# A change to a kernel

A Trainium2 kernel in raw Bass. Each change is traced through the code before it is run; then its result is given, and at the end why.

## The inputs

From the reference program:

~~~python
D_MODEL = 1024
BATCH = 1
SEQ = 2048
DEPTH = 1
HEAD_DIM = 64
ATTN_WIDTH = D_MODEL // 2
N_HEADS = ATTN_WIDTH // HEAD_DIM
N_KV_HEADS = 2
KV_GROUP = N_HEADS // N_KV_HEADS
KV_WIDTH = N_KV_HEADS * HEAD_DIM
WINDOW = 128
ATTN_BLOCK = 128
ROPE_THETA = 10000.0
NEG_INF = -1e30
LRU_WIDTH = D_MODEL - ATTN_WIDTH
LRU_BLOCKS = 8
LRU_BLOCK_DIM = LRU_WIDTH // LRU_BLOCKS
CONV_WIDTH = 4
LRU_C = 8.0
MIX_WIDTH = ATTN_WIDTH + LRU_WIDTH
IN_WIDTH = ATTN_WIDTH + 2 * KV_WIDTH + 2 * LRU_WIDTH
N_EXPERTS = 64
TOP_K = 8
N_GROUPS = 8
TOPK_GROUPS = 4
D_EXPERT = D_MODEL // 4
ROUTED_SCALE = 2.5
MOE_BLOCK = 128
ALPHA = (2.0 * DEPTH) ** 0.25
BETA = (8.0 * DEPTH) ** -0.25
NORM_EPS = 1e-5
kernel_name = "hymba_swa_rglru_moe_deepnorm"
_drawn_inputs = setup_inputs
def setup_inputs(seed: int = 0) -> dict:
    key = jax.random.key(seed)
    ks = jax.random.split(key, 32)
    L = DEPTH
    f32 = jnp.float32
    def nrm(k, shape, scale):
        return jax.random.normal(k, shape, f32) * scale
    u = jax.random.uniform(ks[8], (L, LRU_WIDTH), f32, minval=0.9, maxval=0.999)
    s = u ** (1.0 / LRU_C)
    lam = jnp.log(s) - jnp.log1p(-s)
    return {
        "x": nrm(ks[0], (BATCH, SEQ, D_MODEL), 1.0),
        "w_in": nrm(ks[1], (L, D_MODEL, IN_WIDTH), D_MODEL ** -0.5),
        "conv_w": nrm(ks[2], (L, CONV_WIDTH, LRU_WIDTH), CONV_WIDTH ** -0.5),
        "conv_b": nrm(ks[3], (L, LRU_WIDTH), 0.02),
        "w_rg": nrm(ks[4], (L, LRU_BLOCKS, LRU_BLOCK_DIM, LRU_BLOCK_DIM), LRU_BLOCK_DIM ** -0.5),
        "b_rg": nrm(ks[5], (L, LRU_WIDTH), 0.02),
        "w_ig": nrm(ks[6], (L, LRU_BLOCKS, LRU_BLOCK_DIM, LRU_BLOCK_DIM), LRU_BLOCK_DIM ** -0.5),
        "b_ig": nrm(ks[7], (L, LRU_WIDTH), 0.02),
        "lam": lam,
        "sinks": nrm(ks[9], (L, N_HEADS), 0.5),
        "g_attn": 1.0 + nrm(ks[10], (L, ATTN_WIDTH), 0.02),
        "g_lru": 1.0 + nrm(ks[11], (L, LRU_WIDTH), 0.02),
        "w_out": nrm(ks[12], (L, MIX_WIDTH, D_MODEL), MIX_WIDTH ** -0.5 * BETA),
        "ln1_g": 1.0 + nrm(ks[13], (L, D_MODEL), 0.02),
        "ln1_b": nrm(ks[14], (L, D_MODEL), 0.02),
        "w_router": nrm(ks[15], (L, D_MODEL, N_EXPERTS), D_MODEL ** -0.5),
        "e_bias": nrm(ks[16], (L, N_EXPERTS), 0.01),
        "w_gate": nrm(ks[17], (L, N_EXPERTS, D_MODEL, D_EXPERT), D_MODEL ** -0.5),
        "w_up": nrm(ks[18], (L, N_EXPERTS, D_MODEL, D_EXPERT), D_MODEL ** -0.5),
        "w_down": nrm(ks[19], (L, N_EXPERTS, D_EXPERT, D_MODEL), D_EXPERT ** -0.5 * BETA),
        "ws_gate": nrm(ks[20], (L, D_MODEL, D_EXPERT), D_MODEL ** -0.5),
        "ws_up": nrm(ks[21], (L, D_MODEL, D_EXPERT), D_MODEL ** -0.5),
        "ws_down": nrm(ks[22], (L, D_EXPERT, D_MODEL), D_EXPERT ** -0.5 * BETA),
        "ln2_g": 1.0 + nrm(ks[23], (L, D_MODEL), 0.02),
        "ln2_b": nrm(ks[24], (L, D_MODEL), 0.02),
    }
def setup_inputs(seed=0):
    import zlib
    import numpy as np
    out = dict(_drawn_inputs(seed))
    spreads = {}
    factors = {'b_rg': 4.924, 'b_ig': 4.215, 'sinks': 4.88, 'ln2_g': 2.912, 'ln2_b': 2.849}
    for name, (base, spread) in spreads.items():
        noise = np.random.default_rng([zlib.crc32(name.encode()), seed]).standard_normal(out[name].shape)
        drawn = base * np.exp(spread * noise) if base else spread * noise
        out[name] = __import__('jax').numpy.asarray(drawn.astype(out[name].dtype))
    for name, factor in factors.items():
        out[name] = (out[name] * factor).astype(out[name].dtype)
    return out
~~~

## The kernel

This version passes the check below. Parts that the changes do not touch are left out, as marked.

~~~python
from contextlib import ExitStack
import numpy as np
import concourse.bass as bass
from concourse import mybir
P = 128
D = 1024
SEQ = 2048
TILES = SEQ // P
KC = D // P
HD = 64
HEADS = 8
KVH = 2
# ... lines 13 to 21 left out
EXPERTS = 64
TOP_K = 8
EGROUPS = 8
EG_SIZE = EXPERTS // EGROUPS
TOPK_GROUPS = 4
FE = 256
ROUTED_SCALE = 2.5
BLOCKS = SEQ * TOP_K // P + EXPERTS
ROW_W = D + EXPERTS
ROWS = SEQ + P
ALPHA = 2.0 ** 0.25
EPS = 1e-5
NEG = -1e30
# ... lines 35 to 46 left out
AX = mybir.AxisListType
class Marks:
    def __init__(self, sem, per_turn, lead=0):
        self.sem, self.per_turn, self.lead = sem, per_turn, lead
    def wait(self, eng, turn, count):
        eng.wait_ge(self.sem, turn * self.per_turn + (count + self.lead))
def carry_wait(eng, passed):
    eng.sem_inc(passed, 1)
class Bank:
    def __init__(self, ctx, nc, name, shape, uses, sem, lead=0):
        self.tile = ctx.enter_context(nc.psum_tensor(name, shape, F))
        self.full = Marks(sem(name + "_full").sem, uses, lead)
        self.done = Marks(sem(name + "_done").sem, uses, lead)
# ... lines 60 to 67 left out
def bcast(ap, axis, n):
    pairs = [list(x) for x in ap.ap]
    pairs.insert(axis, [0, n])
    return bass.AP(tensor=ap.tensor, offset=ap.offset, ap=pairs)
def mixer(nc, passed, x, w_in, conv_w, conv_b, w_rg, b_rg, w_ig, b_ig, lam, sinks, g_attn, g_lru,
          ident_h, cos_h, sin_h, mask_h, maskf_h, mixed, ssa, ssl):
    spent = []
    with ExitStack() as ctx:
        def sb(name, shape, dt=F):
            return ctx.enter_context(nc.sbuf_tensor(name, shape, dt))
        def sem(name, per_turn=1):
            spent.append(nc.alloc_semaphore(name=name))
            return Marks(spent[-1], per_turn)
# ... lines 81 to 89 left out
        wr = sb("wr", [P, LC, P])
        wi = sb("wi", [P, LC, P])
        ident = sb("ident", [P, P])
# ... lines 93 to 95 left out
        low = sb("low", [P, P], I32)
# ... lines 97 to 100 left out
        sp = sb("sp", [P, 8, LC])
        nsink = sb("nsink", [P, HEADS])
        first = sb("first", [P, GROUPS])
# ... lines 104 to 111 left out
        V = sb("V", [P, GROUP + 1, P])
        S = sb("S", [P, HEADS, P])
# ... lines 114 to 117 left out
        mx, nm, ds, es, den, dtot, rden = (small[:, i, :] for i in range(7))
# ... lines 119 to 130 left out
        last = GROUP - 1
# ... lines 132 to 135 left out
        psT = [Bank(ctx, nc, f"psT{i}", [P, 8, P], 8, sem, GROUP // 2) for i in range(2)]
# ... lines 137 to 141 left out
        consts_in = sem("consts_in", 0)
# ... lines 143 to 165 left out
        ring = sem("ring", 2)
# ... lines 167 to 204 left out
            def load_x(t, g):
                b, u = T[f"x{t}"]
                b.wait_full(sp_, g, u)
                carry_wait(sp_, passed)
                with sp_.If(g < GROUPS - 1):
                    row = nc.s_assert_within(((g + 2) & (GROUPS - 1)) * GT + t * P, 0, SEQ - P,
                                             skip_runtime_bounds_check_because="the group's number is masked")
                    sp_.dma_start(xs[t][:], x[0, bass.ds(row, P), :]).then_inc(x_in[t].sem, 16)
                with sp_.Else():
                    sp_.nop()
# ... lines 215 to 666 left out
class Step:
    def __init__(self, turn, k):
        self.n, self.turn, self.slot = turn * 2 + k, turn + k // 2, k % 2
    def next(self):
        return Step(self.turn, 1) if self.slot == 0 else Step(self.turn, 2)
    def wait(self, eng, sem, behind=0, per=1, of=None):
        eng.wait_ge(sem, (self.n + 1 - behind) * per + ((of - per) if of else 0))
    def wait_two_behind(self, eng, sem):
        if not (isinstance(self.n, int) and self.n == 0):
            eng.wait_ge(sem, self.n - 1)
    def wait_slot(self, eng, sems, behind=0, per=1):
        eng.wait_ge(sems[self.slot], (self.turn + 1 - behind) * per)
def nothing(s):
    pass
def two_deep(eng, steps, head, tail):
# ... lines 682 to 689 left out
    for f in heads:
        f(Step(0, 0))
    with eng.Fori(0, steps // 2 - 1) as i:
        for k in range(2):
            both(Step(i, k + 1), Step(i, k))
    last = steps // 2 - 1
    both(Step(last, 1), Step(last, 0))
    for f in tails:
        f(Step(last, 1))
def loads_ahead(eng, steps, load, store, last_store=None):
    load(Step(0, 0))
    with eng.Fori(0, steps // 2 - 2) as i:
        for k in range(2):
            load(Step(i, k + 1))
            store(Step(i, k))
    turn = steps // 2 - 2
    load(Step(turn, 1))
# ... lines 707 to 713 stand in the diff
        def ps(name, shape):
            return ctx.enter_context(nc.psum_tensor(name, shape, F))
        def sem(name):
            return ctx.enter_context(nc.semaphore(name))
        wo = raw_gu[:].rearrange("p s k n -> p (s k n)").rearrange("p (k n) -> p k n", n=D)
        wo_hi = sb("wo_hi", [P, KC, D], FR)
        wo_lo = sb("wo_lo", [P, KC, D], FR)
        wr = sb("wrouter", [P, KC, EXPERTS])
        ident = sb("ident2", [P, P])
# ... lines 723 to 729 stand in the diff
        mT = [sb(f"mT{i}", [P, KC, P]) for i in range(2)]
# ... lines 731 to 767 stand in the diff
        mlo_s = sem("mlo_s")
# ... lines 769 to 823 stand in the diff
            nc.gpsimd.memset(nhalf[:], -0.5).then_inc(consts_set, 1)
# ... lines 825 to 841 stand in the diff
                act.dma_start(wr[:], w_router[0].rearrange("(k p) n -> p k n", p=P)).then_inc(consts_in, 16)
                act.dma_start(ident[:], ident_h).then_inc(consts_in, 16)
# ... lines 844 to 1009 stand in the diff
        def ps(name, shape):
            return ctx.enter_context(nc.psum_tensor(name, shape, F))
        def sem(name):
            return ctx.enter_context(nc.semaphore(name))
        BF = mybir.dt.bfloat16
        s_gu = sb("s_gu", [P, 2, KC, 2 * FE], FR)
        s_d = sb("s_d", [P, 2, FE // P, D], FR)
# ... lines 1017 to 1021 left out
        ident = sb("ident3", [P, P])
# ... lines 1023 to 1044 left out
        hT = [sb(f"hT4_{i}", [P, KC, P]) for i in range(2)]
# ... lines 1046 to 1054 left out
        OB = [sb(f"OB{i}", [P, TOP_K, BLOCKS], FR) for i in range(2)]
# ... lines 1056 to 1064 left out
        consts_in = sem("consts3_in")
# ... lines 1066 to 1098 left out
        def _(sp):
# ... lines 1100 to 1104 left out
            def load_h(n):
# ... lines 1106 to 1108 left out
                sp.dma_start(h[n % 2][:], htab[n * P:(n + 1) * P, 0:D]).then_inc(h_in[n % 2], 16)
            def store(n):
                sp.wait_ge(out_s, n + 1)
                sp.dma_start(acc[n * P:(n + 1) * P, :], out[n % 2][:]).then_inc(acc_out[n % 2], 16)
            load_hT(0)
            sp.dma_start(trif[:], tri_h[:, 0, :]).then_inc(consts_in, 16)
            sp.dma_start(token[:], token_h).then_inc(consts_in, 16)
            sp.dma_start(ident[:], ident_h).then_inc(consts_in, 16)
# ... lines 1117 to 1119 left out
            sp.dma_start(htab[SEQ:ROWS, :].rearrange("p (a b) -> p a b", b=EXPERTS),
                         bcast(zeros, 1, ROW_W // EXPERTS)).then_inc(pads_out, 16)
            sp.dma_start(acc[SEQ:ROWS, :].rearrange("p (a b) -> p a b", b=EXPERTS),
                         bcast(zeros, 1, D // EXPERTS)).then_inc(pads_out, 16)
            prefetch_first(sp)
            load_hT(2)
            load_hT(3)
            sp.wait_ge(shared_hi_s, PIECES)
            sp.wait_ge(shared_lo_s, PIECES)
            prefetch_second(sp)
            for n in range(TILES):
                store(n)
                if n + 2 < TILES:
                    load_h(n + 2)
                if n + 4 < TILES:
# ... lines 1135 to 1140 stand in the diff
            for n, (raw, hi, lo) in enumerate(gu_pieces + d_pieces):
                pool.wait_ge(shared_hi_s, n + 1)
                nc.gpsimd.tensor_tensor(lo, raw, hi, ALU.subtract).then_inc(shared_lo_s, 1)
            pool.wait_ge(shared_lo_s, PIECES)
        @block.scalar
        def _(act):
            act.dma_start(iota[:], bcast(iota_h, 0, P)).then_inc(late_in, 16)
            act.dma_start(blockno[:], blockno_h).then_inc(late_in, 16)
            act.dma_start(pad[:], pad_h).then_inc(late_in, 16)
            nc.scalar.activation(cumb[:], cum[:], ACT.Copy).then_inc(cast_s, 1)
            def high(n):
                act.wait_ge(hT_in[n % 2], 16 * (n // 2 + 1))
                if n >= 2:
                    act.wait_ge(gu_s, n - 1)
                nc.scalar.activation(hT_hi[n % 2][:], hT[n % 2][:], ACT.Copy).then_inc(hThi_s, 1)
# ... lines 1156 to 1160 left out
            def high_HT(n):
# ... lines 1162 to 1164 left out
                nc.scalar.activation(HT_hi[:], psH[:, 0:FE].rearrange("p (a b) -> p a b", a=2), ACT.Copy).then_inc(HThi_s, 1)
# ... lines 1166 to 1180 left out
        def _(dve):
            done = [0]
            def link(ins):
                done[0] += 1
                ins.then_inc(seq, 1)
                dve.wait_ge(seq, done[0])
            def low(n):
                dve.wait_ge(hThi_s, n + 1)
                nc.vector.tensor_tensor(hT_lo[n % 2][:], hT[n % 2][:], hT_hi[n % 2][:], ALU.subtract).then_inc(hTlo_s, 1)
# ... lines 1190 to 1377 left out
        def sb(name, shape, dt=F):
            return ctx.enter_context(nc.sbuf_tensor(name, shape, dt))
        def ps(name, shape):
            return ctx.enter_context(nc.psum_tensor(name, shape, F))
        def sem(name):
            return ctx.enter_context(nc.semaphore(name))
        HALF = KC // 2
# ... lines 1385 to 1388 left out
        ident = sb("ident5", [P, P])
# ... lines 1390 to 1398 left out
        gi = [sb(f"gi{i}", [P, 1], I32) for i in range(2)]
# ... lines 1400 to 1409 left out
        turned = [sem(f"turned{i}") for i in range(2)]
# ... lines 1411 to 1439 left out
            def next(self):
                return within((self.word >> NEXT_BIT) & (EXPERTS - 1), 0, EXPERTS - 1)
# ... lines 1442 to 1531 left out
            def high(src, dst, done):
                carry_wait(act, passed)
                nc.scalar.activation(dst, src, ACT.Copy).then_inc(done, 1)
# ... lines 1535 to 1587 left out
            def low(n, src, hi, dst):
                nc.vector.tensor_tensor(dst, src, hi, ALU.subtract).then_inc(dlo_s if n == 2 else gulo_s, 1)
# ... lines 1590 to 1731 left out
def final_norm(nc, passed, ln2_g, ln2_b, acc, out):
    PAIRS = TILES // 2
    with ExitStack() as ctx:
        def sb(name, shape, dt=F):
            return ctx.enter_context(nc.sbuf_tensor(name, shape, dt))
        def sem(name):
            return ctx.enter_context(nc.semaphore(name))
        gain = sb("gain6", [P, D])
        bias = sb("bias6", [P, D])
        nhalf = sb("nhalf6", [P, 1])
# ... lines 1742 to 1744 left out
        st = sb("st6", [P, 2, 6])
        mv = sb("mv6", [P, PAIRS, 2])
# ... lines 1747 to 1750 left out
        ve = sb("ve6", [P, TILES])
        rstd = sb("rstd6", [P, TILES])
        nmr = sb("nmr6", [P, TILES])
# ... lines 1754 to 1760 left out
        stat_s = sem("stat6_s")
# ... lines 1762 to 1767 left out
        zn_s = sem("zn6_s")
        zg_s = sem("zg6_s")
# ... lines 1770 to 1786 left out
            def link(ins):
                done[0] += 1
                ins.then_inc(small_s, 1)
                pool.wait_ge(small_s, done[0])
            def factors(t, mean, ready):
                link(nc.gpsimd.tensor_tensor(rstd[:, t:t + 1], ve[:, t:t + 1], nhalf[:], ALU.pow))
                nc.gpsimd.tensor_tensor(nmr[:, t:t + 1], mean, rstd[:, t:t + 1], ALU.mult).then_inc(ready, 1)
# ... lines 1794 to 1819 left out
        def _(act):
# ... lines 1821 to 1833 left out
            def normalise(t):
                act.wait_ge((even_s, odd_s)[t % 2], t // 2 + 1)
                nc.scalar.activation(o[:, t, :], z[:, t, :], ACT.Identity, scale=rstd[:, t:t + 1],
                                     bias=nmr[:, t:t + 1]).then_inc(zn_s, 1)
# ... lines 1838 to 1875 left out
def decoder_layer(nc, x, w_in, conv_w, conv_b, w_rg, b_rg, w_ig, b_ig, lam, sinks, g_attn, g_lru, w_out,
                  ln1_g, ln1_b, w_router, e_bias, w_gate, w_up, w_down, ws_gate, ws_up, ws_down, ln2_g, ln2_b,
                  ident_h, cos_h, sin_h, mask_h, maskf_h, before_h, tri_h, token_h, blockno_h, iota_h, pad_h, out):
    mixed = nc.dram_tensor("mixed", [TILES, P, KC, P], F).ap()
    htab = nc.dram_tensor("htab", [ROWS, ROW_W], F).ap()
    hT_d = nc.dram_tensor("hT_d", [TILES, P, KC, P], F).ap()
    acc = nc.dram_tensor("acc", [ROWS, D], F).ap()
    with ExitStack() as ctx:
        def sb(name, shape, dt=F):
            return ctx.enter_context(nc.sbuf_tensor(name, shape, dt))
        ssa = sb("ssa", [P, TILES])
        ssl = sb("ssl", [P, TILES])
        idx = sb("idx", [P, WORDS], I32)
        table = sb("table", [1, WORDS + W_SLOTS + EXPERTS], I32)
        n_turns = sb("n_turns", [1, 1], I32)
        passed = ctx.enter_context(nc.semaphore("passed"))
        spent = mixer(nc, passed, x, w_in, conv_w, conv_b, w_rg, b_rg, w_ig, b_ig, lam, sinks, g_attn, g_lru,
              ident_h, cos_h, sin_h, mask_h, maskf_h, mixed, ssa, ssl)
        raw_gu = sb("raw_gu", [P, W_SLOTS, KC, 2 * FE])
        raw_d = sb("raw_d", [P, W_SLOTS, FE // P, D])
        loaded = [ctx.enter_context(nc.semaphore(n)) for n in ("gate_in", "up_in", "down_in")]
# ... lines 1897 to 1902 stand in the diff
            load_expert(eng, w_gate, w_up, w_down, 0, 0, raw_gu, raw_d, loaded)
        def prefetch_second(eng):
            for sm in loaded:
                eng.wait_ge(sm, 16)
            load_expert(eng, w_gate, w_up, w_down, 1, 1, raw_gu, raw_d, loaded)
        with ExitStack() as routing:
            def sbr(name, shape):
                return routing.enter_context(nc.sbuf_tensor(name, shape, F))
            mask = sbr("mask", [P, TILES, EXPERTS])
            cum = sbr("cum", [P, TILES + 1, EXPERTS])
            dpf = sbr("dpf", [P, TILES, TOP_K])
# ... lines 1914 to 1922 stand in the diff
    f = np.float32
    inv = (10000.0 ** (-np.arange(0, HD, 2) / HD)).astype(f)
    ang = np.arange(SEQ, dtype=f)[:, None] * inv[None, :]
    i = np.arange(P)
    low = i[None, :] <= i[:, None]
    g = np.arange(EGROUPS)
    return {
        "ident_h": np.eye(P, dtype=f),
        "cos_h": np.cos(ang),
        "sin_h": np.sin(ang),
        "mask_h": low.astype(np.int32),
        "maskf_h": np.stack([low.T, ~low.T], 1).astype(f),
# ... lines 1935 to 1941 left out
_INS = ["x", "w_in", "conv_w", "conv_b", "w_rg", "b_rg", "w_ig", "b_ig", "lam", "sinks", "g_attn", "g_lru", "w_out",
        "ln1_g", "ln1_b", "w_router", "e_bias", "w_gate", "w_up", "w_down", "ws_gate", "ws_up", "ws_down",
        "ln2_g", "ln2_b"]
_OUTS = [((1, SEQ, D), "float32")]
def kernel(**inputs):
# ... lines 1947 to 1953 left out
    for name in _INS + list(consts):
        a = _np.ascontiguousarray(inputs[name] if name in inputs else consts[name])
        arrays[f"in_{name}_dram"] = a
        args.append(nc.dram_tensor(f"in_{name}_dram", a.shape, _mybir.dt.from_np(a.dtype), kind="ExternalInput").ap())
    for i, (shape, dtype) in enumerate(_OUTS):
        dt = _mybir.dt.from_np(_np.dtype(dtype))
        args.append(nc.dram_tensor(f"out_{i}_dram", shape, dt, kind="ExternalOutput").ap())
# ... lines 1961 to 1964 left out
~~~

## The check

Each version is built for the chip and then run in the instruction-level simulator with its race detector on. The run must end, and the outputs must be finite and agree with the reference within bounds. A version can fail by a data race, a semaphore race, a deadlock, NaN or inf, wrong values, a read of memory that it has not written, or a refusal by the build. The simulator fills memory that was never written with NaN and refuses most reads of bytes that still belong to an earlier tile.

## Change 1, to the kernel above

~~~diff
--- before.py
+++ after.py
@@ -707,7 +707,9 @@
     for n in range(4):
         (store if n < 2 or last_store is None else last_store)(Step(turn, n))
 def output_and_route(nc, passed, x, w_out, ln1_g, ln1_b, w_router, e_bias, ident_h, before_h, mixed, ssa, ssl,
-                     htab, hT_d, mask, cum, raw_gu, prefetch, row_out, hT_out, spent):
+                     htab, hT_d, mask, cum, raw_gu, prefetch, row_out, hT_out, wt_out, spent):
+    HALF = KC // 2
+    routes = [(t, 2) for t in range(0, TILES - 2, 2)] + [(TILES - 2, 1), (TILES - 1, 1)]
     with ExitStack() as ctx:
         def sb(name, shape, dt=F):
             return ctx.enter_context(nc.sbuf_tensor(name, shape, dt))
@@ -723,7 +725,7 @@
         before = sb("before", [P, EGROUPS, EGROUPS])
         gain = sb("gain1", [P, D])
         bias = sb("bias1", [P, D])
-        ebias = sb("ebias", [P, EXPERTS])
+        ebias = sb("ebias", [P, 2, EXPERTS])
         rms = sb("rms", [P, 2, TILES])
         eps = sb("eps2", [P, 1])
         nhalf = sb("nhalf2", [P, 1])
@@ -731,37 +733,34 @@
         xt = [sb(f"xt{i}", [P, D]) for i in range(2)]
         mT_hi = [sb(f"mT_hi{i}", [P, KC, P], FR) for i in range(2)]
         mT_lo = [sb(f"mT_lo{i}", [P, KC, P], FR) for i in range(2)]
-        xa = sb("xa", [P, D])
         z = sb("z", [P, D])
-        zn = sb("zn", [P, D])
-        row = [sb(f"row{i}", [P, ROW_W]) for i in range(2)]
+        h = [sb(f"h2_{i}", [P, D]) for i in range(2)]
         hT = [sb(f"hT{i}", [P, KC, P]) for i in range(2)]
         st = sb("st", [P, 2, 6])
         mv = sb("mv", [P, 2])
         ve = sb("ve", [P, 1])
         rstd = sb("rstd", [P, 1])
-        nmr = sb("nmr", [P, 1])
-        sc = sb("sc", [P, EXPERTS])
-        sel = sb("sel", [P, EXPERTS])
-        g8 = sb("g8", [P, EGROUPS, 8])
-        gs = sb("gs", [P, EGROUPS])
-        c1 = sb("c1", [P, EGROUPS, EGROUPS])
-        c2 = sb("c2", [P, EGROUPS, EGROUPS])
-        grank = sb("grank", [P, EGROUPS])
-        gm = sb("gm", [P, EGROUPS])
-        gneg = sb("gneg", [P, EGROUPS])
-        msel = sb("msel", [P, EXPERTS])
-        rep = sb("rep", [P, EXPERTS])
-        top = sb("top", [P, 8])
-        wts = sb("wts", [P, EXPERTS])
-        wsum = sb("wsum", [P, 1])
-        wrec = sb("wrec", [P, 1])
+        sc = [sb(f"sc{i}", [P, 2, EXPERTS]) for i in range(2)]
+        sel = sb("sel", [P, 2 * EGROUPS, 2, EG_SIZE])
+        pairs = sb("pairs", [P, 2 * EGROUPS, EG_SIZE // 2, EG_SIZE])
+        gs = sb("gs", [P, 2, EGROUPS])
+        c1 = sb("c1", [P, 2, EGROUPS, EGROUPS])
+        c2 = sb("c2", [P, 2, EGROUPS, EGROUPS])
+        grank = sb("grank", [P, 2 * EGROUPS])
+        gneg = sb("gneg", [P, 2 * EGROUPS])
+        msel = sb("msel", [P, 2, EXPERTS])
+        rep = sb("rep", [P, 2, EXPERTS])
+        top = sb("top", [P, 2, 8])
+        wts = sb("wts", [P, 2, EXPERTS])
+        wsum = sb("wsum", [P, 2])
+        wrec = sb("wrec", [P, 2])
+        wrow = [sb(f"wrow{i}", [P, 2, EXPERTS]) for i in range(2)]
         psA = ps("psA", [P, 2, 512])
         psL = ps("psL", [P, 2, 512])
         psT = ps("psT_2", [P, KC, P])
         psR = ps("psR", [P, 512])
         consts_in = sem("consts2_in")
-        wo_in = [sem(f"wo_in{i}") for i in range(KC // 2)]
+        wo_in = [sem(f"wo_in{i}") for i in range(HALF)]
         wohi_s = sem("wohi_s")
         wolo_s = sem("wolo_s")
         mhi_s = sem("mhi_s")
@@ -769,55 +768,71 @@
         consts_set = sem("consts2_set")
         mixed_in = [sem(f"mixed_in{i}") for i in range(2)]
         xt_in = [sem(f"xt_in{i}") for i in range(2)]
-        proj_s = sem("proj_s")
+        projA_s = sem("projA_s")
+        projL_s = sem("projL_s")
         xa_s = sem("xa_s")
-        z_s = sem("z_s")
+        z1_s = sem("z1_s")
+        z2_s = sem("z2_s")
         stat_s = sem("stat_s")
-        pool_s = sem("pool_s")
-        nmr_s = sem("nmr_s")
-        zn_s = sem("zn_s")
+        ve_s = sem("ve_s")
+        rstd_s = sem("rstd_s")
+        zg_s = sem("zg_s")
         h_s = sem("h_s")
         hTps_s = sem("hTps_s")
         hT_s = sem("hT_s")
         logit_s = sem("logit_s")
         sc_s = sem("sc_s")
-        topk_s = sem("topk_s")
-        w_s = sem("w_s")
-        z1_s = sem("z1_s")
-        zg_s = sem("zg_s")
+        chain_s = sem("chain_s")
         wt_s = sem("wt_s")
-        TOPK_STEPS = 15
+        used_s = sem("used_s")
         block = ctx.enter_context(nc.Block())
         @block.sync
         def _(sp):
-            def load_wo(h):
-                sp.dma_start(wo[:, 2 * h:2 * h + 2, :],
-                             w_out[0, 2 * h * P:(2 * h + 2) * P, :].rearrange("(k p) n -> p k n", p=P)).then_inc(wo_in[h], 16)
+            def load_wo(q):
+                sp.dma_start(wo[:, 2 * q:2 * q + 2, :],
+                             w_out[0, 2 * q * P:(2 * q + 2) * P, :].rearrange("(k p) n -> p k n", p=P)).then_inc(wo_in[q], 16)
+            def load_mixed(n):
+                if n >= 2:
+                    sp.wait_ge(mlo_s, n - 1)
+                sp.dma_start(mT[n % 2][:], mixed[n]).then_inc(mixed_in[n % 2], 16)
+            def load_x(n):
+                if n >= 2:
+                    sp.wait_ge(z1_s, n - 1)
+                sp.dma_start(xt[n % 2][:], x[0, n * P:(n + 1) * P, :]).then_inc(xt_in[n % 2], 16)
+            def store_h(n):
+                sp.wait_ge(h_s, n + 1)
+                sp.dma_start(htab[n * P:(n + 1) * P, 0:D], h[n % 2][:]).then_inc(row_out[n % 2], 16)
+            def store_hT(n):
+                sp.wait_ge(hT_s, n + 1)
+                sp.dma_start(hT_d[n], hT[n % 2][:]).then_inc(hT_out[n % 2], 16)
+            def store_weights(r):
+                t, w = routes[r]
+                sp.wait_ge(wt_s, r + 1)
+                sp.dma_start(htab[t * P:(t + w) * P, D:ROW_W].rearrange("(t p) e -> p t e", p=P),
+                             wrow[r % 2][:, 0:w, :]).then_inc(wt_out[r % 2], 16)
             load_wo(0)
-            sp.dma_start(mT[0][:], mixed[0]).then_inc(mixed_in[0], 16)
-            for h in range(1, KC // 2):
-                load_wo(h)
-            sp.dma_start(xt[0][:], x[0, 0:P, :]).then_inc(xt_in[0], 16)
-            sp.dma_start(mT[1][:], mixed[1]).then_inc(mixed_in[1], 16)
-            sp.dma_start(xt[1][:], x[0, P:2 * P, :]).then_inc(xt_in[1], 16)
-            def stores(s):
-                s.wait(sp, w_s)
-                carry_wait(sp, passed)
-                sp.dma_start(htab[bass.ds(s.n * P, P), :], row[s.slot][:]).then_inc(row_out[s.slot], 16)
-                s.wait(sp, hT_s)
-                carry_wait(sp, passed)
-                sp.dma_start(hT_d[bass.ds(s.n, 1)].rearrange("a p k t -> p (a k) t"),
-                             hT[s.slot][:]).then_inc(hT_out[s.slot], 16)
-            def loads(s):
-                s.wait(sp, mlo_s)
-                carry_wait(sp, passed)
-                sp.dma_start(mT[s.slot][:], mixed[bass.ds(s.n + 2, 1)].rearrange("a p k t -> p (a k) t")).then_inc(mixed_in[s.slot], 16)
-                s.wait(sp, xa_s)
-                carry_wait(sp, passed)
-                sp.dma_start(xt[s.slot][:], x[0, bass.ds((s.n + 2) * P, P), :]).then_inc(xt_in[s.slot], 16)
+            load_mixed(0)
+            for q in range(1, HALF):
+                load_wo(q)
+            load_x(0)
+            load_mixed(1)
+            load_x(1)
             sp.wait_ge(wolo_s, KC)
             prefetch(sp)
-            loads_ahead(sp, TILES, loads, stores)
+            load_mixed(2)
+            for n in range(TILES + 1):
+                if n:
+                    store_h(n - 1)
+                if n + 3 < TILES:
+                    load_mixed(n + 3)
+                if n + 2 < TILES:
+                    load_x(n + 2)
+                if n:
+                    store_hT(n - 1)
+                if n % 2 == 0 and n >= 4:
+                    store_weights(n // 2 - 2)
+            for r in range(len(routes) - 3, len(routes)):
+                store_weights(r)
         @block.gpsimd
         def _(pool):
             nc.gpsimd.memset(eps[:], EPS).then_inc(consts_set, 1)
@@ -825,17 +840,15 @@
             nc.gpsimd.memset(cum[:, 0, :], 0.0).then_inc(consts_set, 1)
             pool.wait_ge(consts_set, 3)
             nc.clear_and_free_semaphores(spent)
-            def rsqrt(s):
-                s.wait(pool, stat_s, per=3)
-                carry_wait(pool, passed)
-                nc.gpsimd.tensor_scalar(ve[:], mv[:, 1:2], EPS, None, ALU.add).then_inc(pool_s, 1)
-                pool.wait_ge(pool_s, 2 * s.n + 1)
-                nc.gpsimd.tensor_tensor(rstd[:], ve[:], nhalf[:], ALU.pow).then_inc(pool_s, 1)
-            def low(s):
-                s.wait(pool, mhi_s)
-                carry_wait(pool, passed)
-                nc.gpsimd.tensor_tensor(mT_lo[s.slot][:], mT[s.slot][:], mT_hi[s.slot][:], ALU.subtract).then_inc(mlo_s, 1)
-            two_deep(pool, TILES, low, rsqrt)
+            for n in range(TILES):
+                pool.wait_ge(stat_s, 3 * n + 3)
+                if n:
+                    pool.wait_ge(rstd_s, n)
+                nc.gpsimd.tensor_scalar(ve[:], mv[:, 1:2], EPS, None, ALU.add).then_inc(ve_s, 1)
+                pool.wait_ge(ve_s, n + 1)
+                if n:
+                    pool.wait_ge(h_s, n)
+                nc.gpsimd.tensor_tensor(rstd[:], ve[:], nhalf[:], ALU.pow).then_inc(rstd_s, 1)
         @block.scalar
         def _(act):
             with nc.allow_non_contiguous_dma("small constants"):
@@ -844,166 +857,223 @@
                 act.dma_start(before[:], bcast(before_h, 0, P)).then_inc(consts_in, 16)
                 act.dma_start(gain[:], bcast(ln1_g[0], 0, P)).then_inc(consts_in, 16)
                 act.dma_start(bias[:], bcast(ln1_b[0], 0, P)).then_inc(consts_in, 16)
-                act.dma_start(ebias[:], bcast(e_bias[0], 0, P)).then_inc(consts_in, 16)
+                act.dma_start(ebias[:], bcast(bcast(e_bias[0], 0, 2), 0, P)).then_inc(consts_in, 16)
             act.wait_ge(consts_set, 3)
             nc.scalar.activation(rms[:, 0, :], ssa, ACT.Sqrt, scale=1.0 / ATT, bias=eps[:]).then_inc(consts_set, 1)
             nc.scalar.activation(rms[:, 1, :], ssl, ACT.Sqrt, scale=1.0 / LRU, bias=eps[:]).then_inc(consts_set, 1)
-            def high(s):
-                s.wait_slot(act, mixed_in, per=16)
-                if not isinstance(s.n, int) or s.n >= 2:
-                    act.wait_ge(proj_s, (s.n - 1) * 2)
-                nc.scalar.activation(mT_hi[s.slot][:], mT[s.slot][:], ACT.Copy).then_inc(mhi_s, 1)
+            def high(n):
+                act.wait_ge(mixed_in[n % 2], 16 * (n // 2 + 1))
+                if n >= 2:
+                    act.wait_ge(projL_s, n - 1)
+                nc.scalar.activation(mT_hi[n % 2][:], mT[n % 2][:], ACT.Copy).then_inc(mhi_s, 1)
+            def scale_x(n):
+                act.wait_ge(xt_in[n % 2], 16 * (n // 2 + 1))
+                nc.scalar.activation(xt[n % 2][:], xt[n % 2][:], ACT.Copy, scale=ALPHA).then_inc(xa_s, 1)
+            def turned(n):
+                act.wait_ge(hTps_s, n + 1)
+                if n >= 2:
+                    act.wait_ge(hT_out[n % 2], 16 * (n // 2))
+                nc.scalar.activation(hT[n % 2][:], psT[:], ACT.Copy).then_inc(hT_s, 1)
+            def scores(n):
+                r = min(n // 2, TILES // 2 - 1) if n < TILES - 1 else len(routes) - 1
+                act.wait_ge(logit_s, n + 1)
+                if r >= 2:
+                    act.wait_ge(used_s, r - 1)
+                nc.scalar.activation(sc[r % 2][:, n - routes[r][0], :], psR[:, 0:EXPERTS], ACT.Sigmoid).then_inc(sc_s, 1)
             for c in range(KC):
                 act.wait_ge(wo_in[c // 2], 16)
                 nc.scalar.activation(wo_hi[:, c, :], wo[:, c, :], ACT.Copy).then_inc(wohi_s, 1)
                 if c == 0:
-                    high(Step(0, 0))
-            def head(s):
-                if not (isinstance(s.n, int) and s.n == TILES - 1):
-                    high(s.next())
-                s.wait_slot(act, xt_in, per=16)
-                s.wait(act, z1_s, behind=1)
-                nc.scalar.activation(xa[:], xt[s.slot][:], ACT.Copy, scale=ALPHA).then_inc(xa_s, 1)
-            def normalise(s):
-                s.wait(act, nmr_s)
-                nc.scalar.activation(zn[:], z[:], ACT.Identity, scale=rstd[:], bias=nmr[:]).then_inc(zn_s, 1)
-            def turned(s):
-                s.wait(act, hTps_s)
-                act.wait_ge(hT_out[s.slot], 16 * s.turn)
-                nc.scalar.activation(hT[s.slot][:], psT[:], ACT.Copy).then_inc(hT_s, 1)
-            def scores(s):
-                s.wait(act, logit_s)
-                s.wait(act, w_s, behind=1)
-                nc.scalar.activation(sc[:], psR[:, 0:EXPERTS], ACT.Sigmoid).then_inc(sc_s, 1)
-            two_deep(act, TILES, (head, nothing, normalise), (turned, scores))
+                    high(0)
+            scale_x(0)
+            for n in range(TILES + 1):
+                if n + 1 < TILES:
+                    high(n + 1)
+                    scale_x(n + 1)
+                if n:
+                    turned(n - 1)
+                    scores(n - 1)
         @block.vector
         def _(dve):
+            done = [0]
+            def link(ins):
+                done[0] += 1
+                ins.then_inc(chain_s, 1)
+                dve.wait_ge(chain_s, done[0])
+            def low(n):
+                dve.wait_ge(mhi_s, n + 1)
+                nc.vector.tensor_tensor(mT_lo[n % 2][:], mT[n % 2][:], mT_hi[n % 2][:], ALU.subtract).then_inc(mlo_s, 1)
+            def add_attention(n):
+                dve.wait_ge(projA_s, n + 1)
+                dve.wait_ge(xa_s, n + 1)
+                if n:
+                    dve.wait_ge(h_s, n)
+                nc.vector.scalar_tensor_tensor(out=z[:], in0=psA[:].rearrange("p a b -> p (a b)"), scalar=rms[:, 0, n:n + 1],
+                                               in1=xt[n % 2][:], op0=ALU.mult, op1=ALU.add).then_inc(z1_s, 1)
+            def add_lru(n):
+                dve.wait_ge(z1_s, n + 1)
+                dve.wait_ge(projL_s, n + 1)
+                nc.vector.scalar_tensor_tensor(out=z[:], in0=psL[:].rearrange("p a b -> p (a b)"), scalar=rms[:, 1, n:n + 1],
+                                               in1=z[:], op0=ALU.mult, op1=ALU.add).then_inc(z2_s, 1)
+            def statistics(n):
+                dve.wait_ge(z2_s, n + 1)
+                for hf in range(2):
+                    nc.vector.bn_stats(st[:, hf, :], z[:, hf * 512:(hf + 1) * 512]).then_inc(stat_s, 1)
+                dve.wait_ge(stat_s, 3 * n + 2)
+                if n:
+                    dve.wait_ge(ve_s, n)
+                nc.vector.bn_aggr(mv[:], st[:].rearrange("p a b -> p (a b)")).then_inc(stat_s, 1)
+            def centre(n):
+                dve.wait_ge(stat_s, 3 * n + 3)
+                nc.vector.scalar_tensor_tensor(out=z[:], in0=z[:], scalar=mv[:, 0:1], in1=gain[:],
+                                               op0=ALU.subtract, op1=ALU.mult).then_inc(zg_s, 1)
+            def norm(n):
+                dve.wait_ge(zg_s, n + 1)
+                dve.wait_ge(rstd_s, n + 1)
+                if n >= 2:
+                    dve.wait_ge(row_out[n % 2], 16 * (n // 2))
+                    dve.wait_ge(hTps_s, n - 1)
+                nc.vector.scalar_tensor_tensor(out=h[n % 2][:], in0=z[:], scalar=rstd[:], in1=bias[:],
+                                               op0=ALU.mult, op1=ALU.add).then_inc(h_s, 1)
+            def group_scores(r):
+                t, w = routes[r]
+                G = w * EGROUPS
+                dve.wait_ge(sc_s, t + w)
+                s = sc[r % 2][:, 0:w, :].rearrange("p t (g e) -> p (t g) e", g=EGROUPS)
+                b = ebias[:, 0:w, :].rearrange("p t (g e) -> p (t g) e", g=EGROUPS)
+                link(nc.vector.tensor_tensor(sel[:, 0:G, :, :], bcast(s, 2, 2), bcast(b, 2, 2), ALU.add))
+                first = sel[:, 0:G, 0, :]
+                partner = bass.AP(tensor=first.tensor, offset=first.offset + 1,
+                                  ap=[list(first.ap[0]), [2 * EG_SIZE, G], [1, EG_SIZE // 2], [1, EG_SIZE]])
+                link(nc.vector.tensor_tensor(pairs[:, 0:G, :, :], bcast(first, 2, EG_SIZE // 2), partner, ALU.add))
+                link(nc.vector.tensor_reduce(gs[:, 0:w, :].rearrange("p t g -> p (t g)"),
+                                             pairs[:, 0:G, :, :].rearrange("p g s e -> p g (s e)"), AX.X, ALU.max))
+            def group_order(r):
+                w = routes[r][1]
+                gj = bcast(gs[:, 0:w, :], 2, EGROUPS)
+                gi = bcast(gs[:, 0:w, :], 3, EGROUPS)
+                link(nc.vector.tensor_tensor(c2[:, 0:w], gj, gi, ALU.is_equal))
+                link(nc.vector.tensor_tensor(c2[:, 0:w], c2[:, 0:w], bcast(before[:], 1, w), ALU.mult))
+                link(nc.vector.tensor_tensor(c1[:, 0:w], gj, gi, ALU.is_gt))
+                link(nc.vector.tensor_tensor(c1[:, 0:w], c1[:, 0:w], c2[:, 0:w], ALU.add))
+            def allowed(r):
+                w = routes[r][1]
+                G = w * EGROUPS
+                link(nc.vector.tensor_reduce(grank[:, 0:G], c1[:, 0:w].rearrange("p t i j -> p (t i) j"), AX.X, ALU.add))
+                link(nc.vector.tensor_scalar(gneg[:, 0:G], grank[:, 0:G], float(TOPK_GROUPS), NEG, ALU.is_ge, ALU.mult))
+                link(nc.vector.tensor_tensor(msel[:, 0:w, :].rearrange("p t (g e) -> p (t g) e", g=EGROUPS),
+                                             sel[:, 0:G, 0, :], bcast(gneg[:, 0:G], 2, EG_SIZE), ALU.add))
+                for i in range(w):
+                    last = nc.vector.max(top[:, i, :], msel[:, i, :])
+                link(last)
+                for i in range(w):
+                    last = nc.vector.match_replace(out=rep[:, i, :], in_to_replace=top[:, i, :], in_values=msel[:, i, :],
+                                                   imm_value=4 * NEG)
+                link(last)
+            def weights(r):
+                t, w = routes[r]
+                link(nc.vector.tensor_tensor(mask[:, t:t + w, :], rep[:, 0:w, :], msel[:, 0:w, :], ALU.not_equal))
+                for i in range(w):
+                    link(nc.vector.tensor_tensor(cum[:, t + i + 1, :], cum[:, t + i, :], mask[:, t + i, :], ALU.add))
+                nc.vector.tensor_tensor(wts[:, 0:w, :], sc[r % 2][:, 0:w, :], mask[:, t:t + w, :], ALU.mult).then_inc(used_s, 1)
+                dve.wait_ge(used_s, r + 1)
+                link(nc.vector.tensor_reduce(wsum[:, 0:w], wts[:, 0:w, :], AX.X, ALU.add))
+                link(nc.vector.reciprocal(wrec[:, 0:w], wsum[:, 0:w]))
+                if r >= 2:
+                    dve.wait_ge(wt_out[r % 2], 16 * (r // 2))
+                nc.vector.scalar_tensor_tensor(out=wrow[r % 2][:, 0:w, :], in0=wts[:, 0:w, :], scalar=ROUTED_SCALE,
+                                               in1=bcast(wrec[:, 0:w], 2, EXPERTS), op0=ALU.mult, op1=ALU.mult).then_inc(wt_s, 1)
             dve.wait_ge(consts_set, 5)
             nc.vector.reciprocal(rms[:], rms[:]).then_inc(consts_set, 1)
             dve.wait_ge(consts_set, 6)
             for c in range(KC):
                 dve.wait_ge(wohi_s, c + 1)
                 nc.vector.tensor_tensor(wo_lo[:, c, :], wo[:, c, :], wo_hi[:, c, :], ALU.subtract).then_inc(wolo_s, 1)
+                if c == 1:
+                    low(0)
             dve.wait_ge(consts_in, 16 * 6)
-            def head(s):
-                s.wait(dve, proj_s, per=2, behind=0, of=1)
-                s.wait(dve, xa_s)
-                s.wait(dve, zn_s, behind=1)
-                nc.vector.scalar_tensor_tensor(out=z[:], in0=psA[:].rearrange("p a b -> p (a b)"),
-                                               scalar=rms[:, 0, bass.ds(s.n, 1)], in1=xa[:],
-                                               op0=ALU.mult, op1=ALU.add).then_inc(z1_s, 1)
-                s.wait(dve, z1_s)
-                s.wait(dve, proj_s, per=2)
-                nc.vector.scalar_tensor_tensor(out=z[:], in0=psL[:].rearrange("p a b -> p (a b)"),
-                                               scalar=rms[:, 1, bass.ds(s.n, 1)], in1=z[:],
-                                               op0=ALU.mult, op1=ALU.add).then_inc(z_s, 1)
-                s.wait(dve, z_s)
-                for h in range(2):
-                    nc.vector.bn_stats(st[:, h, :], z[:, h * 512:(h + 1) * 512]).then_inc(stat_s, 1)
-                dve.wait_ge(stat_s, 3 * s.n + 2)
-                carry_wait(dve, passed)
-                nc.vector.bn_aggr(mv[:], st[:].rearrange("p a b -> p (a b)")).then_inc(stat_s, 1)
-            def factors(s):
-                s.wait(dve, pool_s, per=2)
-                s.wait(dve, stat_s, per=3)
-                nc.vector.scalar_tensor_tensor(out=nmr[:], in0=mv[:, 0:1], scalar=-1.0, in1=rstd[:],
-                                               op0=ALU.mult, op1=ALU.mult).then_inc(nmr_s, 1)
-            def gain_bias(s):
-                s.wait(dve, zn_s)
-                dve.wait_ge(row_out[s.slot], 16 * s.turn)
-                nc.vector.tensor_tensor(row[s.slot][:, 0:D], zn[:], gain[:], ALU.mult).then_inc(zg_s, 1)
-                s.wait(dve, zg_s)
-                nc.vector.tensor_tensor(row[s.slot][:, 0:D], row[s.slot][:, 0:D], bias[:], ALU.add).then_inc(h_s, 1)
-            def chain(s, done):
-                def link(ins):
-                    nonlocal done
-                    done += 1
-                    ins.then_inc(topk_s, 1)
-                    dve.wait_ge(topk_s, s.n * TOPK_STEPS + done)
-                    return done
-                return link
-            def group_best(s):
-                link = chain(s, 0)
-                s.wait(dve, sc_s)
-                link(nc.vector.tensor_tensor(sel[:], sc[:], ebias[:], ALU.add))
-                carry_wait(dve, passed)
-                for e in range(EGROUPS):
-                    last = nc.vector.max(g8[:, e, :], sel[:, e * EG_SIZE:(e + 1) * EG_SIZE])
-                link(last)
-            def group_order(s):
-                link = chain(s, 2)
-                link(nc.vector.tensor_tensor(gs[:], g8[:, :, 0], g8[:, :, 1], ALU.add))
-                gj = bcast(gs[:], 1, EGROUPS)
-                gi = bcast(gs[:], 2, EGROUPS)
-                link(nc.vector.tensor_tensor(c2[:], gj, gi, ALU.is_equal))
-                link(nc.vector.tensor_tensor(c2[:], c2[:], before[:], ALU.mult))
-                link(nc.vector.tensor_tensor(c1[:], gj, gi, ALU.is_gt))
-                link(nc.vector.tensor_tensor(c1[:], c1[:], c2[:], ALU.add))
-            def choose(s):
-                link = chain(s, 7)
-                link(nc.vector.tensor_reduce(grank[:], c1[:], AX.X, ALU.add))
-                link(nc.vector.tensor_scalar(gm[:], grank[:], float(TOPK_GROUPS), None, ALU.is_lt))
-                link(nc.vector.tensor_scalar(gneg[:], gm[:], -NEG, NEG, ALU.mult, ALU.add))
-                link(nc.vector.tensor_tensor(msel[:].rearrange("p (g e) -> p g e", g=EGROUPS),
-                                             sel[:].rearrange("p (g e) -> p g e", g=EGROUPS),
-                                             bcast(gm[:], 2, EG_SIZE), ALU.mult))
-                link(nc.vector.tensor_tensor(msel[:].rearrange("p (g e) -> p g e", g=EGROUPS),
-                                             msel[:].rearrange("p (g e) -> p g e", g=EGROUPS),
-                                             bcast(gneg[:], 2, EG_SIZE), ALU.add))
-                carry_wait(dve, passed)
-                link(nc.vector.max(top[:], msel[:]))
-                carry_wait(dve, passed)
-                link(nc.vector.match_replace(out=rep[:], in_to_replace=top[:], in_values=msel[:], imm_value=4 * NEG))
-                m = mask[:, bass.ds(s.n, 1), :].rearrange("p a e -> p (a e)")
-                assert link(nc.vector.tensor_tensor(m, rep[:], msel[:], ALU.not_equal)) == TOPK_STEPS
-                nc.vector.tensor_tensor(cum[:, bass.ds(s.n + 1, 1), :].rearrange("p a e -> p (a e)"),
-                                        cum[:, bass.ds(s.n, 1), :].rearrange("p a e -> p (a e)"), m, ALU.add).then_inc(wt_s, 1)
-                nc.vector.tensor_tensor(wts[:], sc[:], m, ALU.mult).then_inc(wt_s, 1)
-                dve.wait_ge(wt_s, 4 * s.n + 2)
-                nc.vector.tensor_reduce(wsum[:], wts[:], AX.X, ALU.add).then_inc(wt_s, 1)
-                dve.wait_ge(wt_s, 4 * s.n + 3)
-                nc.vector.reciprocal(wrec[:], wsum[:]).then_inc(wt_s, 1)
-                dve.wait_ge(wt_s, 4 * s.n + 4)
-                nc.vector.tensor_scalar(row[s.slot][:, D:ROW_W], wts[:], wrec[:], ROUTED_SCALE,
-                                        ALU.mult, ALU.mult).then_inc(w_s, 1)
-            two_deep(dve, TILES, (head, factors, gain_bias), (group_best, group_order, choose))
+            low(1)
+            add_attention(0)
+            for n in range(1, TILES + 1):
+                r = (n - 3) // 2
+                add_lru(n - 1)
+                statistics(n - 1)
+                centre(n - 1)
+                if n >= 3:
+                    (group_scores if n % 2 else allowed)(r)
+                norm(n - 1)
+                if n + 1 < TILES:
+                    low(n + 1)
+                if n < TILES:
+                    add_attention(n)
+                if n >= 3:
+                    (group_order if n % 2 else weights)(r)
+            for r in range(len(routes) - 2, len(routes)):
+                group_scores(r)
+                group_order(r)
+                allowed(r)
+                weights(r)
         @block.tensor
         def _(pe):
-            def head(s):
-                s.wait(pe, mhi_s)
-                s.wait(pe, z1_s, behind=1)
-                pe.wait_ge(wolo_s, KC // 2)
-                half(s, psA, 0, 0)
-                half(s, psA, 0, 1).then_inc(proj_s, 1)
-                s.wait(pe, z_s, behind=1)
-                pe.wait_ge(wolo_s, KC)
-                half(s, psL, 4, 0)
-            def half(s, acc, k0, h):
-                for n, (left, right) in enumerate(((mT_hi, wo_hi), (mT_hi, wo_lo), (mT_lo, wo_hi))):
-                    if n == 2 and k0 == 0 and h == 0:
-                        s.wait(pe, mlo_s)
-                    for k in range(4):
-                        m = nc.tensor.matmul(acc[:, h, :], left[s.slot][:, k0 + k, :], right[:, k0 + k, h * 512:(h + 1) * 512],
-                                             start=(n == 0 and k == 0), stop=(n == 2 and k == 3))
+            passes = ((mT_hi, wo_hi), (mT_hi, wo_lo), (mT_lo, wo_hi))
+            def half(n, acc, k0, hf):
+                for part, (left, right) in enumerate(passes):
+                    for k in range(k0, k0 + HALF):
+                        m = nc.tensor.matmul(acc[:, hf, :], left[n % 2][:, k, :], right[:, k, hf * 512:(hf + 1) * 512],
+                                             start=(part == 0 and k == k0), stop=(part == 2 and k == k0 + HALF - 1))
                 return m
-            def last_half(s):
-                half(s, psL, 4, 1).then_inc(proj_s, 1)
-            def turn(s):
+            def attention(n):
+                pe.wait_ge(mlo_s, n + 1)
+                pe.wait_ge(z1_s, n)
+                half(n, psA, 0, 0)
+                half(n, psA, 0, 1).then_inc(projA_s, 1)
+            def lru(n, hf):
+                if hf == 0:
+                    pe.wait_ge(z2_s, n)
+                m = half(n, psL, HALF, hf)
+                if hf == 1:
+                    m.then_inc(projL_s, 1)
+            def first_tile():
+                pe.wait_ge(mhi_s, 1)
+                for part, (left, right) in enumerate(passes):
+                    for k in range(KC):
+                        acc, k0 = (psA, 0) if k < HALF else (psL, HALF)
+                        if part < 2:
+                            pe.wait_ge((wohi_s, wolo_s)[part], k + 1)
+                        else:
+                            pe.wait_ge(mlo_s, 1)
+                        for hf in range(2):
+                            m = nc.tensor.matmul(acc[:, hf, :], left[0][:, k, :], right[:, k, hf * 512:(hf + 1) * 512],
+                                                 start=(part == 0 and k == k0), stop=(part == 2 and k == k0 + HALF - 1))
+                        if part == 2 and k == HALF - 1:
+                            m.then_inc(projA_s, 1)
+                m.then_inc(projL_s, 1)
+            def turn(n):
                 pe.wait_ge(consts_in, 16 * 6)
-                s.wait(pe, h_s)
-                s.wait(pe, hT_s, behind=1)
+                pe.wait_ge(h_s, n + 1)
+                if n:
+                    pe.wait_ge(hT_s, n)
                 for k in range(KC):
-                    m = nc.tensor.transpose(psT[:, k, :], row[s.slot][:, k * P:(k + 1) * P], ident[:])
+                    m = nc.tensor.transpose(psT[:, k, :], h[n % 2][:, k * P:(k + 1) * P], ident[:])
                 m.then_inc(hTps_s, 1)
-            def route(s):
-                s.wait(pe, hT_s)
-                s.wait(pe, sc_s, behind=1)
+            def route(n):
+                pe.wait_ge(hT_s, n + 1)
+                if n:
+                    pe.wait_ge(sc_s, n)
                 for k in range(KC):
-                    m = nc.tensor.matmul(psR[:, 0:EXPERTS], hT[s.slot][:, k, :], wr[:, k, :], start=(k == 0), stop=(k == KC - 1))
+                    m = nc.tensor.matmul(psR[:, 0:EXPERTS], hT[n % 2][:, k, :], wr[:, k, :], start=(k == 0), stop=(k == KC - 1))
                 m.then_inc(logit_s, 1)
-            two_deep(pe, TILES, (head, last_half), (turn, route))
+            first_tile()
+            for n in range(1, TILES):
+                attention(n)
+                lru(n, 0)
+                turn(n - 1)
+                lru(n, 1)
+                route(n - 1)
+            turn(TILES - 1)
+            route(TILES - 1)
 def place_and_share(nc, ident_h, tri_h, token_h, blockno_h, iota_h, pad_h, mask, cum, dpf, dbf, tv, table, n_turns, idx,
-                    shared_in, raw_gu, raw_d, htab, hT_d, acc, prefetch_first, prefetch_second, row_out, hT_out):
+                    shared_in, raw_gu, raw_d, htab, hT_d, acc, prefetch_first, prefetch_second, row_out, hT_out, wt_out):
     with ExitStack() as ctx:
         def sb(name, shape, dt=F):
             return ctx.enter_context(nc.sbuf_tensor(name, shape, dt))
@@ -1135,6 +1205,7 @@
                     load_hT(n + 4)
             for k in range(2):
                 sp.wait_ge(acc_out[k], 16 * TILES // 2)
+                sp.wait_ge(wt_out[k], 16 * (5 - k))
             sp.wait_ge(pads_out, 32)
         @block.gpsimd
         def _(pool):
@@ -1897,6 +1968,7 @@
         shared_in = ctx.enter_context(nc.semaphore("shared_in"))
         row_out = [ctx.enter_context(nc.semaphore(f"row_out{i}")) for i in range(2)]
         hT_out = [ctx.enter_context(nc.semaphore(f"hT_out{i}")) for i in range(2)]
+        wt_out = [ctx.enter_context(nc.semaphore(f"wt_out{i}")) for i in range(2)]
         def prefetch_shared(eng):
             load_expert(eng, *(w.unsqueeze(1) for w in (ws_gate, ws_up, ws_down)), 0, 1, raw_gu, raw_d, [shared_in] * 3)
         def prefetch_first(eng):
@@ -1914,9 +1986,9 @@
             dbf = sbr("dbf", [P, TILES, TOP_K])
             tv = sbr("tv", [P, TILES, TOP_K])
             output_and_route(nc, passed, x, w_out, ln1_g, ln1_b, w_router, e_bias, ident_h, before_h, mixed,
-                             ssa[:], ssl[:], htab, hT_d, mask, cum, raw_gu, prefetch_shared, row_out, hT_out, spent)
+                             ssa[:], ssl[:], htab, hT_d, mask, cum, raw_gu, prefetch_shared, row_out, hT_out, wt_out, spent)
             place_and_share(nc, ident_h, tri_h, token_h, blockno_h, iota_h, pad_h, mask, cum, dpf, dbf, tv, table, n_turns, idx,
-                            shared_in, raw_gu, raw_d, htab, hT_d, acc, prefetch_first, prefetch_second, row_out, hT_out)
+                            shared_in, raw_gu, raw_d, htab, hT_d, acc, prefetch_first, prefetch_second, row_out, hT_out, wt_out)
         experts(nc, passed, w_gate, w_up, w_down, ident_h, htab, acc, table, n_turns, idx, raw_gu, raw_d, loaded)
         final_norm(nc, passed, ln2_g, ln2_b, acc, out)
 def shape_constants():
~~~

### Trace

1. Diff order.
 - Signature: adds `wt_out`; the body adds `HALF`, `routes`.
 - SBUF: `ebias` widened; `xa`, `zn`, `row` and `nmr` removed; `h`, paired `sc`, `pairs`, `wrow` added; routing buffers gain a two-tile dimension.
 - PSUM names unchanged.
 - Semaphores: `projA_s`/`projL_s`, `ve_s`, `rstd_s`, `chain_s` and `used_s` replace old counters; `wt_s` stays.
 - SP: unrolled loads and stores, new `store_weights`.
 - Pool: only `ve`, `rstd`. `low` moves to DVE.
 - ACT: unrolled, `xt` scaled in place.
 - DVE: two tiles per routing pass.
 - PE: unrolled, with `first_tile`.
 - `place_and_share`: final wait on `wt_out`.
 - `decoder_layer`: allocates and passes `wt_out`.

2. `routes`: `range(0, TILES - 2, 2)` with 16 tiles gives t = 0, 2, ..., 12, seven pairs with index 0 to 6. Then (14,1) is index 7 and (15,1) is index 8. The length is 9. Slots r % 2: slot 0 holds 0, 2, 4, 6, 8 (five); slot 1 holds 1, 3, 5, 7 (four).

3. Does `scores` place each tile rightly? n=0,1 go to r=0 columns 0,1. n=13 goes to r=6 column 1. n=14 gives min(7, 7)=7, column 0. n=15 gives 8, column 0. Reuse waits `used_s >= r - 1`; for r=8 that is 7, reached by route 6, the last reader of slot 0. This closes.

4. Can the engines deadlock? Middle trip n=5. DVE `add_lru(4)` needs `projL_s` 5, which PE gives at its n=4 after `turn(3)` (h_s 4, from DVE n=4). `group_scores(1)` needs `sc_s` 4; `scores(3)` is in ACT trip 4, after PE `route(3)` in PE trip 4, whose waits DVE trip 4 already served. `low(6)` needs `mhi_s` 7; ACT `high(6)` in ACT trip 5 needs `mixed_in[0]` 64 (loaded in SP trip 3) and `projL_s` 5. SP trip 5 `load_mixed(8)` needs `mlo_s` 7, which that same `low(6)` gives. `load_x(7)` needs `z1_s` 6 from `add_attention(5)`. No cycle here. The last PE calls `turn(15)` and `route(15)` need h_s 16 from DVE trip 16; the DVE tail then needs sc_s 15 and 16, and sc reuse for n=15 needs used_s 7, from DVE trip 16. No cycle.

5. PE and PSUM. `psA`, `psL` and `psT` are two banks each, `psR` one: seven. `attention(n)` waits `z1_s` n (psA read), `lru` waits `z2_s` n, `turn` waits `hT_s` n, `route` waits `sc_s` n. Each accumulation has one `start` per bank; in `first_tile` the four banks interleave, but a start clears only its own 2 KiB bank, as the Trainium skill's PSUM page states. Closed.

6. Reused SBUF. `mT_lo[n % 2]` written by `low(n)`: `mhi_s` n+1 follows `high`'s wait for `projL_s` n-1, after the PE read tile n-2. `h[n % 2]` waits `row_out` and `hTps_s` n-1. `z` waits `h_s` n. `rstd` waits `h_s` n. `mv` waits `ve_s` n, and `centre` precedes it on DVE through h_s. `xt` is reloaded after `z1_s` n-1. Closed.

7. Routing operands. `partner` starts one element on with steps [16, G], [1, 4], [1, 8]; its largest offset is 1+3+7 = 11 of 16, inside the doubled copy that `sel` holds. Shifts 1 to 4 cover every pair of eight elements, so the maximum is the sum of the best two. `group_order` broadcasts i and j properly. `gneg` is NEG where rank >= 4, else 0. Values close.

8. `wrow` and `store_weights`. In-loop condition: `if n % 2 == 0 and n >= 4: store_weights(n // 2 - 2)`, under `for n in range(TILES + 1)`, so n runs 0 to 16. n=4 gives r=0, n=6 gives r=1, n=14 gives r=5, n=16 gives r=6. The tail is `for r in range(len(routes) - 3, len(routes))`, that is 6, 7, 8. Is route 6 stored twice? Yes: once at n=16 and once as the first tail trip. The second call's wait `wt_s >= 7` already holds, so nothing sits between the two DMAs.

9. What orders the two? Both write `htab[12*P:14*P, D:ROW_W]` from `wrow[0]`. SP does not wait on `wt_out[0]` between them. The Trainium skill's DMA page says two DMAs through the same engine or queue are not ordered; only a wait on the first's completion semaphore orders them. So two unordered DRAM writes hit the same bytes on every schedule, though with the same values.

10. Consequence at `weights(8)`: it waits `wt_out[0] >= 16 * 4` = 64 and then writes `wrow[0]`. Stores 0, 2, 4, 6 alone reach 64. The repeated store of 6 also reads `wrow[0]` and adds 16 to the same semaphore, and no wait covers its read. The write of `wrow[0]` is therefore unordered with the second DMA's read. The count 64 can also be met by a mix of the two DMAs' partial increments, which is a semaphore ambiguity.

11. Final wait: `sp.wait_ge(wt_out[k], 16 * (5 - k))` asks 80 and 64. Slot 0 actually gets stores 0, 2, 4, 6, 6, 8 = 96; slot 1 gets 64. The 80 fits five stores, which confirms that one is surplus. Store 8 need not have landed at 80 if the others have, so later reads of its weights rows are not covered by this wait either.

12. Weighing: the deadlock, space and value checks close. The surplus store of route 6 is certain. Its first effect in time is the second write to the same htab rows with nothing between, then the uncovered read of `wrow[0]`; the semaphore ambiguity at 64 and 80 comes at or after that. The forecast is a data race, with a semaphore race as the nearest alternative.

Verdict before the run: it fails with a data race (chance of passing: 6 in 100).

### Result

The version failed with a data race.

~~~text
RaceCondition: Single-core race (core 0)
WRITE(htab) without proper synchronization with prior op WRITE(htab) that updates wt_out0 to 64, but this WRITE only waited on wt_out0 >= 48. Both are SDMA packets (numbered per (queue, engine) ring, over the whole run, in the order their producers registered them): prior is packets on HWDGE queue of SP (qSPDynamicHW) engines 0,1,2,3,4,5,6,7,8,9,10,11,12,13,14,15 (#148 on engine 0); current is packets on HWDGE queue of SP (qSPDynamicHW) engines 0,1,2,3,4,5,6,7,8,9,10,11,12,13,14,15 (#149 on engine 0): same ring (engine 0), but no packet from #148 up to (not including) #149 carries DMB or WB, a [cut]
Prior Instruction I-1778 :  SP DMACopy wait:S[wt_s]>=7 out=[dt.float32@htab_set+1672192:[[1088, 128], [139264, 2], [1, 64]]] in=[dt.float32@wrow0_set:[[128, 128], [64, 2], [1, 64]]] queue=qSPDynamicHW mode=Copy oob_is_err=True cce_op=AluOpType.bypass single_packet=False ant_dge_precooked=True  update:S[wt_out0]+=16
Current Instruction I-1780 :  SP DMACopy wait:S[wt_s]>=7 out=[dt.float32@htab_set+1672192:[[1088, 128], [139264, 2], [1, 64]]] in=[dt.float32@wrow0_set:[[128, 128], [64, 2], [1, 64]]] queue=qSPDynamicHW mode=Copy oob_is_err=True cce_op=AluOpType.bypass single_packet=False ant_dge_precooked=True  update:S[wt_out0]+=16
~~~

## Trying a fix

Steps 8 and 9 found this fault. I-1778 and I-1780 both wait `wt_s` >= 7 and write `htab` at offset 1672192, row 1536 (12 * 128), column 1024; the prior one brings `wt_out0` to 64, only 48 was waited on. The message is cut. The tail must store only routes 7 and 8.

~~~diff
--- before.py
+++ after.py
@@ -832,5 +832,5 @@
                 if n % 2 == 0 and n >= 4:
                     store_weights(n // 2 - 2)
-            for r in range(len(routes) - 3, len(routes)):
+            for r in range(len(routes) - 2, len(routes)):
                 store_weights(r)
         @block.gpsimd
~~~

The loop stores routes 0 to 6 and the tail 7 and 8, each once. `wt_out[0]` gets five stores, 80, and `wt_out[1]` four, 64, matching `16 * (5 - k)`. `weights(8)` now waits at 64 for exactly stores 0, 2, 4 and 6, so its write follows every earlier read of `wrow[0]`. No count elsewhere moves. The remaining risk is a second fault hidden behind this race, in the rewritten routing or in left-out consumers; the printed waits appear to close. Chance of passing: 86 in 100.

The patched version passed the check.

The run confirms that the tail's surplus store was the only fault the check met; the patched version was not run on a chip. The patch cures it: each route is stored once, and no wait is added. It gives up no overlap and no part of the change. The cause says "The tail must store only routes 7 and 8", but ending the loop's weight stores at n = 14 and keeping the tail of three would serve as well.

## Why change 1 failed

The rule is that of the Trainium skill's DMA page: two writes on one ring are not ordered with each other, and a wait on the first's completion semaphore orders them. Before the change each row's stores came once, and `gain_bias` waited on `row_out` before it rewrote the slot.

On a chip the two writes carry the same values. The surplus read of `wrow[0]` is not covered by `weights(8)`'s wait for 64. That route has width 1 and rewrites only the first tile's part of the slot, so wrong weights for tile 12 are possible but need a very late DMA; not run.

The trace in hindsight. The forecast was right. Step 8 decided it by counting the stores, and step 9 supplied the missing wait on `wt_out[0]`; both hold.

The failing run stopped at the first race, so it did not test the follow-on faults of steps 10 and 11: the uncovered read of `wrow[0]`, and 80 waited for against 96 given. The patched version has neither, since slot 0 then receives five stores, 80 in all. Its pass agrees with the closures of steps 3 to 7 in the simulator.

To carry over. Where a loop's stores lag behind its work and a tail issues the rest, list the indices that the loop body issues and those that the tail issues. Check that each index occurs once, or that a wait on the first store's completion stands before the second, and that the semaphore total equals the final wait.
